# A change to a kernel

A Trainium2 kernel in Tile. Each change is traced through the code before it is run; then its result is given, and at the end why.

## The inputs

From the reference program:

~~~python
D_MODEL = 1024
BATCH = 1
SEQ = 512
DEPTH = 2
GRID_W = 64
CTX_LEN = 256
EPS = 1e-6
D_LRU = D_MODEL // 4
LRU_HEADS = 4
LRU_HEAD_DIM = D_LRU // LRU_HEADS
CONV_W = 4
LRU_C = 8.0
MLA_V = 64
MLA_NOPE = 64
MLA_ROPE = 32
MLA_QK = MLA_NOPE + MLA_ROPE
D_MLA = D_MODEL // 2
MLA_HEADS = D_MLA // MLA_V
Q_RANK = 3 * D_MODEL // 8
KV_RANK = D_MODEL // 4
ROPE_FREQS = MLA_ROPE // 4
ROPE_BASE = 10000.0
D_POOL = D_MODEL // 4
POOL_WINDOWS = (2, 4, 8, 16)
POOL_GROUPS = len(POOL_WINDOWS)
POOL_GROUP_DIM = D_POOL // POOL_GROUPS
D_MIX = D_LRU + D_MLA + D_POOL
IN_SPLITS = (D_LRU, 2 * D_LRU, 2 * D_LRU + Q_RANK, 2 * D_LRU + Q_RANK + KV_RANK,
             2 * D_LRU + Q_RANK + KV_RANK + MLA_ROPE)
D_IN = IN_SPLITS[-1] + D_POOL
D_FF = 4 * D_MODEL
Q_BLOCK = 128
kernel_name = "hybrid_rglru_mla_pool_diffusion_block"
F32 = jnp.float32
~~~

The reference program's inputs, by name, type and shape:

~~~text
x: float32 [1, 512, 1024]
c: float32 [1, 1024]
ctx: float32 [1, 256, 1024]
c_ctx: float32 [1024]
w_mod: float32 [2, 1024, 6144]
b_mod: float32 [2, 6144]
g_norm1: float32 [2, 1024]
g_norm2: float32 [2, 1024]
w_in: float32 [2, 1024, 1440]
conv_w: float32 [2, 4, 256]
conv_b: float32 [2, 256]
lru_w_a: float32 [2, 2, 4, 64, 64]
lru_b_a: float32 [2, 2, 256]
lru_w_x: float32 [2, 2, 4, 64, 64]
lru_b_x: float32 [2, 2, 256]
lru_lambda: float32 [2, 2, 256]
g_q_lat: float32 [2, 384]
w_uq: float32 [2, 384, 768]
g_kv_lat: float32 [2, 256]
w_ukv: float32 [2, 256, 1024]
g_qn: float32 [2, 96]
g_kn: float32 [2, 96]
w_pool: float32 [2, 4, 64, 64]
pool_scale: float32 [2, 256]
w_out: float32 [2, 1024, 1024]
w_ff1: float32 [2, 1024, 4096]
w_ff2: float32 [2, 4096, 1024]
~~~

## The kernel

This version passes the check below. Parts that the changes do not touch are left out, as marked.

~~~python
from contextlib import ExitStack
import numpy as np
import concourse.bass as bass
import concourse.tile as tile
from concourse import mybir
from concourse._compat import with_exitstack
F32 = mybir.dt.float32
F32R = mybir.dt.float32r
I32 = mybir.dt.int32
BF16 = mybir.dt.bfloat16
AF = mybir.ActivationFunctionType
ALU = mybir.AluOpType
AX = mybir.AxisListType
D = 1024
L = 512
C = 256
T = L + C
# ... lines 18 to 20 left out
DEPTH = 2
# ... lines 22 to 26 left out
ROPE_BASE = 10000.0
HEADS = 8
NPAIR = HEADS // 2
Q_RANK, KV_RANK = 384, 256
WINDOWS = (2, 4, 8, 16)
# ... lines 32 to 45 stand in the diff
    "tb0 zkr f1 q0 de1 ka0 de0 q1 qz0 ro0 KP0 f1 qz1 q2 sc0 KS0 sc1 KB0 lg0 qz2 QP0 VA0 QP1 lg1 gz0 qe0 lo0 gz1 "
    "QS0 KD0 lo1 VA1 S0 KP1 QS1 S1 S2 KS1 S3 S4 X0 KB1 X1 F0 S5 S6 f1 S7 QP3 QP2 S8 KD1 QS3 X2 S9 QS2 KP2 S10 F1 "
    "S11 f1 F2 S12 X3 KS2 S13 X4 F3 S14 X5 S15 X6 F4 S16 F5 X7 QP5 S17 f1 KB2 F6 S18 S19 S20 QP4 S21 F7 X8 S22 "
    "QS4 VA2 F8 KD2 S23 KP3 VA3 S24 QS5 X9 f1 KS3 S25 X10 S26 S27 F9 X11 F10 F11 S28 E0 X12 S29 S30 QP7 S31 X13 "
    "E1 KB3 F12 f1 S32 S33 QP6 E2 S34 S35 X14 F13 QS6 X15 KD3 S36 E3 S37 E4 F14 f1 F15 S38 QS7 f1 X16 S39 E5 X17 "
# ... lines 51 to 58 left out
PLACE = {
    "xc.h": "vg", "xc.l": "vg", "mx.h": "vg", "mx.l": "vv", "lat.h": "vs", "lat.l": "vg", "q.h": "ss", "q.l": "gg",
    "y.h": "sv", "y.l": "vg", "ye.h": "gs", "ye.l": "vv", "key.m": "vg", "key.h": "vv", "key.l": "gg",
    "scan.m": "gg", "out.a": "gv", "out.m": "gv", "rope.m": "gg", "lat.a": "gg", "sq.a": "gg", "conv": "ss",
    "pv.c": "ss", "v.c": "sv", "t.c0": "ss", "t.c1": "ss", "t.c2": "ss", "t.c3": "ss", "gate.m": "gv", "p.n": "gg",
    "kx.0": "ss", "kx.1": "sv", "z.0": "sv", "z.1": "vv", "ql.h": "sg", "mod.c": "ss", "pw.h": "ss", "kx.r": "ss",
    "mix.m": "gv", "mix.s": "gg", "pool": "gv",
}
EARLY, LATE = (0, 1, 6, 7), (2, 3, 4, 5)
# ... lines 68 to 70 left out
def block_names():
    names = []
    for l in range(DEPTH):
        names += [(l, "mod", g, n, kk) for g in range(3) for n in range(4) for kk in range(4)
                  if not by_rows(l, g, n // 2)]
        names += [(l, "modt", j) for j in range(48) if by_rows(l, j // 16, j // 8 % 2)]
        names += [(l, "in", m) for m in MIX_TILES]
# ... lines 78 to 85 stand in the diff
PRM = {}
_n = 0
for _name, _w in (("g1", 8), ("g2", 8), ("cw", 8), ("cb", 2), ("ba", 4), ("bx", 4), ("lam", 4), ("gq", 3), ("gkv", 2),
                  ("gq_n", 1), ("gk", 1), ("gkr", 1), ("ps", 2), ("bm", 48)):
    PRM[_name] = (_n, _w)
# ... lines 91 to 94 left out
class Weights:
    def __init__(self, K, order, loads, splits):
        self.K, self.order, self.loads, self.splits = K, order, loads, splits
        self.at = self.loaded = self.split = 0
        self.raw, self.parts = {}, {}
        self.asked = []
    def advance(self, at):
        K, nc = self.K, self.K.nc
        while self.loaded < min(len(self.order), at + 1 + self.loads):
            name = self.order[self.loaded]
            raw = K.rawp.tile([128, 1024], F32, tag="raw", name="raw")
            K.load(raw, K.wb[BLOCK_AT[name]])
            self.raw[name] = raw
# ... lines 108 to 113 stand in the diff
                nc.scalar.copy(hi, raw)
                r3, h3 = (t.rearrange("p (k m) -> p k m", k=KD)[:, :, 0:64] for t in (raw, hi))
                nc.vector.tensor_tensor(h3, r3, h3.bitcast(F32), ALU.subtract)
                self.parts[name] = (hi,)
                self.split += 1
                continue
            lo = K.wp.tile([128, 1024], F32R, tag="w", name="wlo")
            nc.scalar.copy(hi, raw)
            nc.vector.tensor_tensor(lo, raw, hi.bitcast(F32), ALU.subtract)
            self.parts[name] = (hi, lo)
            self.split += 1
    def get(self, name):
        if self.order is None:
            self.asked.append(name)
            return (FAKE,) if name[2:] == ("kr",) else (FAKE, FAKE)
        assert self.order[self.at] == name, (self.order[self.at], name)
# ... lines 130 to 135 stand in the diff
    def __call__(self, *a, **k):
        return self
    def __getitem__(self, i):
        return self
    def __enter__(self):
        return self
    def __exit__(self, *a):
        return False
FAKE = Fake()
# ... lines 145 to 151 stand in the diff
        self.layer = 0
        self.stage_name, self.before, self.within = None, [], []
    def slot(self, name, dt=F32):
        tag = "f" if name in FLOW[self.layer].split() else "s"
        return self.sp.tile([128, W], dt, tag=tag, name=name, bufs=NFLOW if tag == "f" else NSLOT)
    def tiny(self, n, name="ty", tag="ty"):
        return self.tp.tile([128, n], F32, tag=tag, name=name, bufs=16)
    def psA(self, name="pa"):
        return self.pp.tile([128, 1024], F32, tag="A", name=name, bufs=2)
    def psB(self, name="pb"):
        return self.pp.tile([128, 512], F32, tag="B", name=name, bufs=4)
    def par(self, l, name, i=0):
        at, w = PRM[name]
# ... lines 165 to 169 left out
    def tt(self, what, out, a, b, op):
# ... lines 171 to 186 left out
    def mm3(self, lhs, rhs, segs, first, last):
        nc = self.nc
        (lh, ll), (rh, rl) = lhs, rhs
        passes = ((lh, rh), (lh, rl), (ll, rh))
        for i, (a, b) in enumerate(passes):
            for ps, ca, cb in segs:
                nc.tensor.matmul(ps, lhsT=a[:, ca], rhs=b[:, cb],
                                 start=first and i == 0, stop=last and i == 2)
    def split(self, name, src, n):
        hi, lo = self.slot(name + "h", F32R), self.slot(name + "l", F32R)
# ... lines 197 to 204 left out
        self.fn(y, ln, AF.Exp, scale=-0.5)
# ... lines 206 to 224 left out
    def load(self, out, in_):
        ins = self.nc.sync.dma_start(out=out, in_=in_)
        if self.w.order is not None:
            self.tc.keep_in_program_order(ins)
# ... lines 229 to 234 left out
        self.before, self.within = self.within[-8:], []
# ... lines 236 to 247 left out
    def run_fill(self, n=1):
        for _ in range(n):
            if self.fill:
                self.fill.pop(0)()
    def consts(self):
        nc, cp = self.nc, self.cp
# ... lines 254 to 274 left out
        at = l * NPRM + PRM["lam"][0]
# ... lines 276 to 294 left out
    def mod_block(self, l, g, n, kk):
        nc = self.nc
        hi, lo = self.w.get((l, "mod", g, n, kk))
        if kk == 0:
            self.modps = self.psB("modps")
        ps = self.modps
# ... lines 301 to 304 left out
        if kk == 3:
            row = self.slot("row")
# ... lines 307 to 315 left out
            if (l, g) not in self.mod:
                self.mod[l, g] = self.cp.tile([128, 32], F32, name=f"mod{l}_{g}")
            m = self.mod[l, g].rearrange("p (v j) -> p v j", v=2)[:, :, n * 4:n * 4 + 4]
            nc.vector.tensor_tensor(m, p4[:, 0], t, ALU.add)
    def mod_rows(self, todo):
        nc = self.nc
        raw, acc = {}, {}
        items = [(l, g, h * 8 + i) for l, g, h in todo for i in range(8)]
        def load(at):
            l, g, i = items[at]
            raw[at] = self.rawp.tile([128, 1024], F32, tag="raw", name="modraw")
            self.load(raw[at], self.wb[BLOCK_AT[l, "modt", g * 16 + i]])
        def item(at):
            if self.cb is None:
                self.cb = [self.wp.tile([128, 1024], F32, tag="w", name=f"cb{v}") for v in range(2)]
                for v, c in enumerate(self.cb):
                    self.load(c, self.cd[v:v + 1, :].to_broadcast([128, 1024]))
            if at == 0:
                load(0)
            if at + 1 < len(items):
                load(at + 1)
            l, g, i = items[at]
# ... lines 338 to 344 stand in the diff
            if i % 8 == 7:
                h = slice(i - 7, i + 1)
                p0 = l * NPRM + PRM["bm"][0] + g * 16 + i - 7
                b = self.prm[:, p0:p0 + 8].unsqueeze(1).to_broadcast([128, 2, 8])
                if (l, g) not in self.mod:
                    self.mod[l, g] = self.cp.tile([128, 32], F32, name=f"mod{l}_{g}")
                m = [t.rearrange("p (v j) -> p v j", v=2)[:, :, h] for t in (self.mod[l, g], acc[l, g])]
                nc.vector.tensor_tensor(m[0], m[1], b, ALU.add)
        return [lambda at=at: item(at) for at in range(len(items))]
    def norm_scale(self, l, which):
        nc = self.nc
        g, lo = ((0, 8) if which == 1 else (2, 0))
        sc = self.mod[l, g].rearrange("p (v j) -> p v j", v=2)[:, :, lo:lo + 8]
        at = l * NPRM + PRM[f"g{which}"][0]
        gn = self.prm[:, at:at + 8].unsqueeze(1).to_broadcast([128, 2, 8])
        s = self.cp.tile([128, 2, 8], F32, name=f"s{l}_{which}")
        nc.vector.scalar_tensor_tensor(s, sc, 1.0, gn, ALU.add, ALU.mult)
        gs, ls = ((0, 0) if which == 1 else (1, 8))
        sh = self.mod[l, gs].rearrange("p (v j) -> p v j", v=2)[:, :, ls:ls + 8]
        return s, sh
    def square(self, k, x, n, pool=False):
        nc = self.nc
        def sq_of(o):
            if pool:
                nc.gpsimd.tensor_tensor(o[:, 0:n], x[:, 0:n], x[:, 0:n], ALU.mult)
            else:
                nc.scalar.activation(o[:, 0:n], x[:, 0:n], AF.Square)
        if k == 0:
            self.acc = self.slot("acc")
            sq_of(self.acc)
        else:
            sq = self.slot("sq")
            sq_of(sq)
            add = nc.vector if k == KD - 1 else self.at("sq.a")
            add.tensor_tensor(self.acc[:, 0:n], self.acc[:, 0:n], sq[:, 0:n], ALU.add)
    def scaled(self, k, x, s, sh, ctx):
        nc = self.nc
        hi, lo = self.slot("xh", F32R), self.slot("xl", F32R)
        if sh is not None:
            nc.gpsimd.tensor_copy(hi[:, L:CTX], sh[:, :, k])
            nc.gpsimd.tensor_tensor(lo[:, L:CTX], sh[:, :, k], hi[:, L:CTX].bitcast(F32), ALU.subtract)
        for v, a, b, e in ((0, 0, 0, L),) + (((1, L, CTX, C),) if ctx else ()):
            sc = s[:, v, k:k + 1]
            nc.scalar.activation(hi[:, b:b + e], x[:, a:a + e], AF.Copy, scale=sc)
            nc.vector.scalar_tensor_tensor(lo[:, b:b + e], x[:, a:a + e], sc, hi[:, b:b + e].bitcast(F32),
                                           ALU.mult, ALU.subtract)
        return hi, lo
# ... lines 392 to 394 left out
        for tt in range(nt):
            o = at + tt * step
            nc.tensor.matmul(ps[:, o:o + n], lhsT=sq[:, tt * 128:(tt + 1) * 128], rhs=cols, start=first, stop=last)
    def norm_sums(self, ctx):
        nc = self.nc
        nt = 6 if ctx else 4
        ps = self.psB("nsum")
        self.token_sums(self.acc, self.ones, ps, 0, 1, nt, True, True)
        v = self.tiny(nt)
        nc.vector.tensor_scalar(v, ps[:, 0:nt], 1.0 / D, EPS, ALU.mult, ALU.add)
        return self.rsqrt(v, nt)
    def spread(self, r, nt):
        nc = self.nc
        out = []
        for a, b in ((0, 4), (4, nt)):
            if b <= a:
                continue
            ps = self.psB("spread")
            for tt in range(a, b):
                nc.tensor.transpose(ps[:, (tt - a) * 128:(tt - a + 1) * 128],
                                    r[:, tt:tt + 1].to_broadcast([128, 128]), self.ident)
            out.append(ps)
        return out
    def norm_spread(self, r, ctx):
        nc = self.nc
        ps = self.spread(r, 6 if ctx else 4)
        rb = self.slot("rb")
        nc.gpsimd.memset(rb[:, L:CTX], 1.0)
        nc.scalar.copy(rb[:, 0:L], ps[0])
# ... lines 424 to 438 stand in the diff
                for i in range(2):
                    for p, c in segs:
                        self.nc.tensor.matmul(p, lhsT=wk[0], rhs=xs[k][i][:, c], start=k == 0 and i == 0,
                                         stop=k == KD - 1 and i == 1)
                continue
            self.mm3(wk, xs[k], [(p, slice(0, 128), c) for p, c in segs], k == 0, k == KD - 1)
    def scaled_out(self, ps, ctx, name="t"):
        nc = self.nc
        t = self.slot(name)
        n = TG if ctx else CTX
        o = 0 if ctx else 256
        nc.vector.tensor_tensor(t[:, 0:n], ps[:, o:o + n], self.rb[:, 0:n], ALU.mult)
        return t
    def biased(self, t, dst, ctx, func=AF.Identity):
        nc = self.nc
        nc.scalar.activation(dst[0], t[:, 0:L], func, bias=t[:, L:L + 1])
        if ctx:
            nc.scalar.activation(dst[1], t[:, CTX:TG], func, bias=t[:, L + 1:L + 2])
    def in_tile(self, l, m, ctx, hook=None):
        w = self.w.get((l, "in", m))
        ps = self.psA("inps")
# ... lines 460 to 468 left out
    def lru_conv(self, l, i, t):
        nc = self.nc
        xp = self.slot("lxp")
# ... lines 472 to 485 left out
    def lru_gates(self, l, i, xc, xcs, w):
        nc = self.nc
        st = []
        for d in range(2):
# ... lines 490 to 501 left out
            th = self.slot("th")
# ... lines 503 to 506 left out
    def lru_decay(self, l, i, st):
        nc = self.nc
        for s in st:
            d, r, ig, th = s
            cl, _ = self.cl[l]
            self.fn(r[:, 0:T], r[:, 0:T], AF.Exp, scale=cl[:, d * 2 + i:d * 2 + i + 1])
            a2 = self.slot("a2")
# ... lines 514 to 517 left out
        for d, a, ig, th in st:
            self.fn(th[:, 0:T], th[:, 0:T], AF.Sqrt)
        hs = []
        for d, a, ig, th in st:
# ... lines 522 to 540 left out
    def pool_mix(self, l, i, ps, ctx):
# ... lines 542 to 544 left out
        for v in range(2 if ctx else 1):
# ... lines 546 to 552 left out
            inv = self.slot("inv")
            self.load(inv[:, 0:e], self.tbl[1 + i, :, (L if v else 0):(T if v else L)])
            def step(src, lo, hi, s, p0):
                o = self.slot("ps2")
                self.tt("pool", o[p0:128, lo:hi], src[p0:128, lo - s:hi - s], src[p0:128, lo + s:hi + s], ALU.add)
                return o
# ... lines 559 to 574 left out
        ps = self.psA("plps")
        if i == 0:
            raw = self.rawp.tile([128, 1024], F32, tag="raw", name="pwraw")
# ... lines 578 to 596 left out
        ps = self.psB("lsum")
        n = nt * 128
        acc = None
# ... lines 600 to 618 left out
        hi, lo = self.slot("qlh", F32R), self.slot("qll", F32R)
# ... lines 620 to 649 left out
        sq = self.slot("krsq")
        nc.scalar.activation(sq[:, 0:T], z[:, 0:T], AF.Square)
        self.tt("rope.m", z[:, 0:T], z[:, 0:T], tk[:, 0:T], ALU.mult)
        ps = self.psB("krs")
# ... lines 654 to 656 left out
        ks = [self.slot("kx") for _ in range(2)]
# ... lines 658 to 665 left out
        ps = self.psA("vps")
        for tt in range(3):
# ... lines 668 to 681 left out
        sq = self.slot("knsq")
# ... lines 683 to 695 left out
        ps = self.psB("kns")
        for tt in range(6):
# ... lines 698 to 727 left out
        qf, sq = self.slot("qf"), self.slot("qsq")
# ... lines 729 to 740 left out
        ps = self.psB("qs")
# ... lines 742 to 756 left out
        self.mm3(q, k, [(p, cq, c) for p, c in segs], True, True)
# ... lines 758 to 770 left out
        pieces = (((0, 2), (2, 4), (4, 6)) if keys == T else ((0, 2),))
# ... lines 772 to 790 left out
        ps = self.psB("pv")
# ... lines 792 to 801 left out
        other = slice(0, 64) if odd else slice(64, 128)
# ... lines 803 to 808 left out
        X, self.xs, w, ps = [], [], [], [None, None]
# ... lines 810 to 842 left out
        self.rb = self.norm_spread(r, True)
# ... lines 844 to 847 left out
        sh = self.mod[0, 0].rearrange("p (v j) -> p j v", v=2)[:, 0:8, :]
# ... lines 849 to 866 left out
        row = self.slot("row")
# ... lines 868 to 875 left out
    def mixer(self, l):
        nc = self.nc
        self.layer = l
        last = l == DEPTH - 1
        ctx = not last
        n = T if ctx else L
        nt = 6 if ctx else 4
        ps, z, xc, xcs, mixed, gates, hs, ts = {}, {}, {}, {}, {}, {}, {}, {}
        vt, wp, st, qn, ys, soft, pts, one = {}, {}, {}, {}, {}, {}, {}, {}
        seq = [(h, j) for h in range(HEADS) for j in ((0, 1, 2) if ctx else (0, 1))]
        def tile_in(name):
# ... lines 887 to 891 left out
            hook = None
            if name == "lx1":
                def hook():
                    self.rb = self.norm_spread(one["r"], True)
# ... lines 896 to 899 left out
        def bias(i):
            if l == 0:
                self.first_bias(*one["first"])
        def out(i):
            if l:
                ts[i] = self.scaled_out(ps.pop(f"lx{i}"), True)
# ... lines 906 to 912 left out
        def gate(i):
# ... lines 914 to 974 left out
        def fill(k):
            if not last:
                self.run_fill(k)
        parts, wo, pss = {}, {}, {}
        segs = [(slice(0, 512), slice(0, 512)), (slice(512, T), slice(512, T))][:2 if ctx else 1]
        streams = ((0, 0, L), (1, L, C))[:2 if ctx else 1]
        def y_part(k):
            if k not in parts:
                if k in LATE:
                    y = ys.pop(k - 2)
                else:
                    y = self.slot("yback")
                    self.load(y[:, 0:n], self.yd[l, k % 6 + (k > 5) * 2, :, 0:n])
                parts[k] = self.split("y" if k in LATE else "ye", y, n)
            return parts[k]
        def project(h, m, ks):
            half = (EARLY, LATE)[h]
            if (h, m) not in pss:
                if m % 2 == 0:
                    wo[h] = self.w.get((l, "out", h, m // 2))
                pss[h, m] = self.psA("wo"), wo[h]
            acc, w = pss[h, m]
            for k in ks:
# ... lines 998 to 1005 stand in the diff
            for v, a, e in streams:
# ... lines 1007 to 1016 stand in the diff
                 "po": pool_out, "de": decay, "ro": rope, "qz": q_z, "qe": q_eps, "gz": gelu_z, "sc": scan, "lo": lru_out,
                 "KP": keys, "KS": key_sums, "KB": key_scale, "KD": key_done, "QP": query, "QS": query_scale,
                 "VA": values, "S": score, "X": turn, "F": weigh, "E": early, "L": late, "f": fill}
        for token in ORDER[l].split():
            if token in MIX_TILES:
                tile_in(token)
            elif token[0] == "z":
                wide_z(token[1:])
            else:
# ... lines 1026 to 1121 stand in the diff
            for kk in range(4):
                items.append(lambda nn=nn, kk=kk: self.mod_block(l, g, nn, kk))
        return items
    def run(self):
        nc = self.nc
        self.mod, self.cl, self.cb = {}, {}, None
        self.consts()
        for g in (1, 2):
            self.fill += self.mod_items(0, g)
# ... lines 1131 to 1144 stand in the diff
@with_exitstack
def hybrid_backbone_kernel(ctx: ExitStack, tc, *args):
# ... lines 1147 to 1153 stand in the diff
    pp = ctx.enter_context(tc.tile_pool(name="ps", bufs=2, space=bass.MemoryType.PSUM))
    dp = ctx.enter_context(tc.tile_pool(name="dram", bufs=1, space=bass.MemoryType.DRAM))
    xd = dp.tile([KD, 128, L], F32, name="xd")
    yd = dp.tile([DEPTH, 4, 128, T], F32, name="yd")
# ... lines 1158 to 1164 stand in the diff
    pos = np.arange(L)
    axes = np.stack([(pos // GRID_W), (pos % GRID_W)]).astype(np.float32)
    freqs = np.power(np.float32(ROPE_BASE), -np.arange(FREQS, dtype=np.float32) / np.float32(FREQS)).astype(np.float32)
    ang = (axes[:, None, :] * freqs[None, :, None]).astype(np.float32)
    cos, sin = np.cos(ang), np.sin(ang)
# ... lines 1170 to 1176 left out
    tbl[0, 0:64], tbl[0, 64:96], tbl[0, 96:128] = 1.0, cc, ss
    for i, w in enumerate(WINDOWS):
        for a, e in ((0, L), (L, C)):
# ... lines 1180 to 1193 left out
def _rows(w, k):
    kk, m = w.shape
    return w.reshape(k, 128, m).transpose(1, 0, 2).reshape(128, k * m)
def _layout(i):
    wb = np.zeros((len(BLOCKS), 128, 1024), np.float32)
    prm = np.zeros((128, DEPTH * NPRM), np.float32)
    pw = np.zeros((DEPTH, 128, 256), np.float32)
    for l in range(DEPTH):
# ... lines 1202 to 1210 left out
        for m in MIX_TILES:
# ... lines 1212 to 1217 left out
            wb[BLOCK_AT[l, "in", m]] = _rows(cols, KD)
        gate = wb[BLOCK_AT[l, "gate"]]
        for d in range(2):
            for g, name in enumerate(("lru_w_a", "lru_w_x")):
                for h in range(4):
                    at = ((d * 2 + g) * 2 + h // 2) * 128 + (h % 2) * 64
                    gate[(h % 2) * 64:(h % 2) * 64 + 64, at:at + 64] = i[name][l, d, h]
        ukv = i["w_ukv"][l].reshape(KV_RANK, HEADS, 128)
        wb[BLOCK_AT[l, "v"]] = _rows(np.ascontiguousarray(ukv[:, :, 64:]).reshape(KV_RANK, 512), 2)
        uq = i["w_uq"][l].reshape(Q_RANK, HEADS, QK)
        for p in range(NPAIR):
            e, o = uq[:, 2 * p], uq[:, 2 * p + 1]
            b = wb[BLOCK_AT[l, "pair", p]]
            b[:, 0:384] = _rows(np.concatenate([e, e[:, NOPE:][:, SWAP]], axis=1), 3)
            b[:, 384:768] = _rows(np.concatenate([o, o[:, NOPE:][:, SWAP]], axis=1), 3)
            b[:, 768:] = _rows(np.concatenate([ukv[:, 2 * p, :64], ukv[:, 2 * p + 1, :64]], axis=1), 2)
        for h, ks in enumerate((EARLY, LATE)):
# ... lines 1235 to 1247 stand in the diff
        def put(name, a):
            at, w = PRM[name]
            prm[:, l * NPRM + at:l * NPRM + at + w] = a.reshape(w, 128).T
        put("g1", i["g_norm1"][l])
        put("g2", i["g_norm2"][l])
# ... lines 1253 to 1265 left out
    x0 = np.zeros((KD, 128, T), np.float32)
    x0[:, :, :L] = i["x"][0].T.reshape(KD, 128, L)
    x0[:, :, L:] = i["ctx"][0].T.reshape(KD, 128, C)
    cvec = np.stack([i["c"][0].reshape(KD, 128), i["c_ctx"].reshape(KD, 128)], axis=-1).transpose(1, 0, 2).reshape(128, 16)
    tbl, cst = _tables()
    return [("x0", x0), ("wb", wb), ("pw", pw), ("prm", prm), ("cst", cst), ("tbl", tbl),
            ("cvec", np.ascontiguousarray(cvec))]
def kernel(**inputs):
    import concourse.bacc as _bacc
# ... lines 1275 to 1281 stand in the diff
        args.append(nc.dram_tensor(f"in_{name}_dram", a.shape, _mybir.dt.from_np(a.dtype), kind="ExternalInput").ap())
    args.append(nc.dram_tensor("out_0_dram", (KD, 128, L), F32, kind="ExternalOutput").ap())
    with _tile.TileContext(nc, schedule_with_timeline_sim=True) as tc:
        hybrid_backbone_kernel(tc, *args)
    r = _run(nc, [arrays], core_ids=[0])
    got = r.results[0]["out_0_dram"]
    return np.ascontiguousarray(got.reshape(1, D, L).transpose(0, 2, 1))
~~~

## The check

Each version is built for the chip and then run in the instruction-level simulator with its race detector on. The run must end, and the outputs must be finite and agree with the reference within bounds. A version can fail by a data race, a semaphore race, a deadlock, NaN or inf, wrong values, a read of memory that it has not written, or a refusal by the build. The simulator fills memory that was never written with NaN and refuses most reads of bytes that still belong to an earlier tile. Tile gives a tile its slot at its first write; tiles of one tag take their slots in the order in which the code first writes them, while other ready work may be reordered; a deadlock over slots is found when the kernel is built.

## Change 1, to the kernel above

~~~diff
--- before.py
+++ after.py
@@ -32,14 +32,18 @@
 D_FF = 4096
 KD = D // 128
 W = 776
-GF = 8
 NSK = 5
 FLOW = (
-    "a2 acc gate hh hl inv knsq latn lsq mix p ps2 pth ptl pvt qlh qll rb t th u yh ylru z",
-    "a2 gate hh hl latn lsq lxp mxl p ps2 pth ptl pvt qlh qll row sq t th u yl ylru z",
+    "a2 acc gate inv knsq latn lsq mix p ps2 pth ptl pvt qlh qll rb t th u yh ylru z xz ya yb rr hz yo tt",
+    "a2 gate latn lsq lxp mxl p ps2 pth ptl pvt qlh qll row sq t th u yl ylru z xz ya yb rr hz yo tt",
 )
 NSLOT, NFLOW = 29, 18
-NGF = D_FF // 128 // GF
+NCH = D_FF // 128
+UNITS = NCH // 2
+UG = 2
+NGROUP = UNITS // UG
+KORD = tuple(j + h * KD // 2 for j in range(KD // 2) for h in range(2))
+FIRST, LATER = (1, 6, 5, 2, 7), (3, 4)
 MIX_TILES = ("lx0", "lx1", "pu0", "pu1", "kv0", "kv1", "kr", "q0", "q1", "q2", "lg0", "lg1")
 ORDER = (
     "lx0 lx1 ot1 f2 bi0 ot0 pu0 cv0 cv1 pm0 f1 pu1 ga0 f2 kv0 f4 po0 f1 pm1 kv1 zkv0 zkv1 f4 ga1 kr po1 f1 kn0 "
@@ -78,8 +82,8 @@
         names += [(l, "gate"), (l, "v")]
         names += [(l, "pair", p) for p in range(NPAIR)]
         names += [(l, "out", h, j) for h in range(2) for j in range(KD // 2)]
-        names += [(l, "ff1", c) for c in range(D_FF // 128)]
-        names += [(l, "ff2", g, m) for g in range(NGF) for m in range(KD)]
+        names += [(l, "ff1", c) for c in range(NCH)]
+        names += [(l, "ff2", g, q, h) for g in range(NGROUP) for q in range(KD // 4) for h in range(2)]
     return names
 BLOCKS = block_names()
 BLOCK_AT = {n: i for i, n in enumerate(BLOCKS)}
@@ -108,6 +112,9 @@
             self.loaded += 1
         while self.split < min(len(self.order), at + 1 + self.splits):
             name = self.order[self.split]
+            if name[1] in ("ff1", "ff2"):
+                self.split += 1
+                continue
             raw = self.raw.pop(name)
             hi = K.wp.tile([128, 1024], F32R, tag="w", name="whi")
             if name[2:] == ("kr",):
@@ -130,6 +137,14 @@
         self.advance(self.at)
         self.at += 1
         return self.parts.pop(name)
+    def get_raw(self, name):
+        if self.order is None:
+            self.asked.append(name)
+            return FAKE
+        assert self.order[self.at] == name, (self.order[self.at], name)
+        self.advance(self.at)
+        self.at += 1
+        return self.raw.pop(name)
 class Fake:
     def __getattr__(self, name):
         return self
@@ -145,7 +160,7 @@
 class Kernel:
     def __init__(self, tc, args, pools, order):
         self.tc, self.nc = tc, tc.nc
-        (self.x0, self.wb, self.pw, self.prm_d, self.cst_d, self.tbl, self.cvec, self.out, self.xd, self.yd, self.kd, self.xp, self.cd) = args
+        (self.x0, self.wb, self.pw, self.prm_d, self.cst_d, self.tbl, self.cvec, self.out, self.xd, self.yd, self.kd, self.xp, self.cd, self.xf, self.hd) = args
         (self.cp, self.sp, self.rawp, self.wp, self.tp, self.rowp, self.pp) = pools
         self.w = Weights(self, order, 3, 2)
         self.fill = []
@@ -338,7 +353,7 @@
             if (l, g) not in acc:
                 acc[l, g] = self.cp.tile([128, 32], F32, name=f"modr{l}_{g}")
             r = raw.pop(at)
-            junk = self.sp.tile([128, 1024], BF16, tag="s", name="junk", bufs=NSLOT)
+            junk = self.sp.tile([128, 1024], BF16, tag="f", name="junk", bufs=NFLOW)
             for v, c in enumerate(self.cb):
                 nc.vector.scalar_tensor_tensor(junk, r, 1.0, c, ALU.mult, ALU.mult,
                                                accum_out=acc[l, g][:, v * 16 + i:v * 16 + i + 1])
@@ -424,15 +439,15 @@
         if ctx:
             nc.scalar.copy(rb[:, CTX:TG], ps[1][:, 0:C])
         return rb
-    def gemm_mod(self, ps, w, xs, ctx, hook=None, ks=range(KD), shift=True):
+    def gemm_mod(self, ps, w, xs, ctx, hook=None, ks=KORD, shift=True):
         if ctx and not shift:
             segs = [(ps[:, 0:512], slice(0, 512)), (ps[:, CTX:TG], slice(CTX, TG))]
         elif ctx:
             segs = [(ps[:, 0:512], slice(0, 512)), (ps[:, 512:TG], slice(512, TG))]
         else:
             segs = [(ps[:, 256:512], slice(0, 256)), (ps[:, 512:CTX + 256], slice(256, CTX))]
-        for k in ks:
-            if k == 4 and hook:
+        for at, k in enumerate(ks):
+            if at == 4 and hook:
                 hook()
             wk = [t[:, k * 128:(k + 1) * 128] for t in w]
             if len(wk) == 1:
@@ -998,8 +1013,9 @@
                 i = m % 2 * 4 + half.index(k)
                 wk = [t[:, i * 128:(i + 1) * 128] for t in w]
                 self.mm3(wk, y_part(k), [(acc[:, a], slice(0, 128), b) for a, b in segs], k == half[0], k == half[-1])
-        def add_to(h, m, src):
-            acc, _ = pss.pop((h, m))
+        def add_to(h, i, src):
+            acc, _ = pss.pop((h, i))
+            m = KORD[i]
             x = self.slot("xo")
             self.load(x[:, 0:n], src[m, :, 0:n])
             gate = self.mod[l, 1].rearrange("p (v j) -> p v j", v=2)
@@ -1007,10 +1023,10 @@
                 nc.vector.scalar_tensor_tensor(x[:, a:a + e], acc[:, a:a + e], gate[:, v, m:m + 1], x[:, a:a + e],
                                                ALU.mult, ALU.add)
             return x
-        def early(m):
-            project(0, m, EARLY)
-            x = add_to(0, m, self.x0 if l == 0 else self.xd)
-            nc.gpsimd.dma_start(out=self.xp[l, m, :, 0:n], in_=x[:, 0:n])
+        def early(i):
+            project(0, i, EARLY)
+            x = add_to(0, i, self.x0 if l == 0 else self.xd)
+            nc.gpsimd.dma_start(out=self.xp[l, KORD[i], :, 0:n], in_=x[:, 0:n])
         def late(m):
             project(1, m, LATE[:-1])
         steps = {"bi": bias, "ot": out, "cv": conv, "tb": tables, "pm": pool, "ga": gate, "kn": kv_norm, "ka": kv_apply,
@@ -1026,96 +1042,14 @@
                 name = token.rstrip("0123456789")
                 steps[name](int(token[len(name):]))
         fill(len(self.fill))
-        s, sh = self.norm_scale(l, 2)
-        self.X, self.xs2 = [None] * KD, [None] * KD
-        for m in range(KD):
-            if m == 0:
+        ff = self.ff = FeedForward(self, l)
+        for i in range(KD):
+            if i == 0:
                 for j in [j for h, j in pss]:
                     project(1, j, LATE[-1:])
-            elif (1, m) not in pss:
-                project(1, m, LATE)
-            self.X[m] = add_to(1, m, self.xp[l])
-            self.xs2[m] = self.scaled(m, self.X[m], s, sh, ctx)
-            self.square(m, self.X[m], n)
-    def ffn(self, l):
-        nc = self.nc
-        last = l == DEPTH - 1
-        ctx = not last
-        n = T if ctx else L
-        nch = D_FF // 128
-        hid = {}
-        fills = len(self.fill)
-        done = [0, 0]
-        total = nch + NGF * KD - 10
-        def fl():
-            done[0] += 1
-            want = min(fills, fills * done[0] // total)
-            while done[1] < want:
-                self.run_fill()
-                done[1] += 1
-        def ff1_mm(c, hook=None):
-            w = self.w.get((l, "ff1", c))
-            ps = self.psA("f1")
-            self.gemm_mod(ps, w, self.xs2, ctx, hook)
-            return ps
-        def ff1_out(c, ps):
-            t = self.scaled_out(ps, ctx, "tf")
-            r = self.slot("r")
-            self.biased(t, (r[:, 0:L], r[:, L:T]), ctx, AF.Relu)
-            hi, lo = self.slot("hh", F32R), self.slot("hl", F32R)
-            nc.scalar.activation(hi[:, 0:n], r[:, 0:n], AF.Square)
-            nc.vector.tensor_tensor(r[:, 0:n], r[:, 0:n], r[:, 0:n], ALU.mult)
-            nc.vector.tensor_tensor(lo[:, 0:n], r[:, 0:n], hi[:, 0:n].bitcast(F32), ALU.subtract)
-            hid[c] = (hi, lo)
-        def ff1(c):
-            ff1_out(c, ff1_mm(c))
-            fl()
-        def ff2(g, m):
-            w = self.w.get((l, "ff2", g, m))
-            ps = self.psA("f2")
-            segs = [(ps[:, 0:512], slice(0, 128), slice(0, 512))]
-            if ctx:
-                segs.append((ps[:, 512:T], slice(0, 128), slice(512, T)))
-            for j in range(GF):
-                wk = [t[:, j * 128:(j + 1) * 128] for t in w]
-                self.mm3(wk, hid[g * GF + j], segs, j == 0, j == GF - 1)
-            x = self.X[m]
-            mod = self.mod[l, 2].rearrange("p (v j) -> p v j", v=2)
-            for v, a, e in ((0, 0, L), (1, L, C))[:2 if ctx else 1]:
-                nc.vector.scalar_tensor_tensor(x[:, a:a + e], ps[:, a:a + e], mod[:, v, 8 + m:9 + m], x[:, a:a + e],
-                                               ALU.mult, ALU.add)
-            fl()
-        ps0 = ff1_mm(0)
-        r = self.norm_sums(ctx)
-        def hook():
-            self.rb = self.norm_spread(r, ctx)
-        ps1 = ff1_mm(1, hook)
-        ff1_out(0, ps0)
-        ff1_out(1, ps1)
-        for g in range(NGF):
-            for j in range(2 if g == 0 else 1, GF):
-                ff1(g * GF + j)
-            if g + 1 < NGF:
-                ff1((g + 1) * GF)
-            if g + 1 == NGF and not last:
-                self.run_fill(len(self.fill))
-                s, sh = self.norm_scale(l + 1, 1)
-                self.xs = [None] * KD
-            while g == 0 and not last and done[1] < 8:
-                self.run_fill()
-                done[1] += 1
-            for m in range(KD):
-                ff2(g, m)
-                if g + 1 == NGF:
-                    x = self.X[m]
-                    if last:
-                        nc.sync.dma_start(out=self.out[m], in_=x[:, 0:L])
-                    else:
-                        self.xs[m] = self.scaled(m, x, s, sh, True)
-                        self.square(m, x, T)
-                        nc.gpsimd.dma_start(out=self.xd[m], in_=x[:, 0:L])
-            for j in range(GF):
-                hid.pop(g * GF + j)
+            elif (1, i) not in pss:
+                project(1, i, LATE)
+            ff.stream(i, add_to(1, i, self.xp[l]))
     def mod_items(self, l, g):
         items = []
         for nn in (nn for nn in range(4) if not by_rows(l, g, nn // 2)):
@@ -1131,14 +1065,270 @@
         self.fill += self.mod_rows([(0, g, h) for g in (1, 2) for h in range(2) if (g, h) != (2, 1) and by_rows(0, g, h)])
         self.mixer(0)
         self.fill += self.mod_rows([(0, 2, 1)] + [(1, g, h) for g in range(3) for h in range(2)])
-        self.ffn(0)
+        self.ff.run()
         self.mixer(1)
-        self.ffn(1)
+        self.ff.run()
+class FeedForward:
+    def __init__(self, K, l):
+        self.K, self.nc, self.l = K, K.nc, l
+        self.last = l == DEPTH - 1
+        self.ctx = not self.last
+        self.n = T if self.ctx else L
+        self.nh = self.n // 2
+        self.n1 = self.nh + 2
+        self.s, self.sh = K.norm_scale(l, 2)
+        self.xq = [None] * (KD // 2)
+        self.z, self.hq, self.y = {}, {}, {}
+        self.rb = None
+        self.pieces = lambda g: [(0, self.nh, 0, 0), (self.nh + g, L - self.nh, 0, self.nh)] + (
+            [(L + g, C, 1, L)] if self.ctx else [])
+        nc = self.nc
+        self.low_w = {1: nc.vector, 2: nc.vector, 4: nc.vector, 5: nc.gpsimd, 6: nc.gpsimd, 7: nc.gpsimd, 3: nc.gpsimd}
+        self.low_q = {1: nc.vector, 2: nc.vector, 3: nc.vector, 5: nc.gpsimd, 6: nc.gpsimd, 7: nc.gpsimd, 4: nc.gpsimd}
+        self.jobs = [Hidden(self, u) for u in range(UNITS)]
+        self.jobs += [Output(self, g, m) for g in range(NGROUP) for m in range(KD // 2)]
+    def parts(self, hi, lo, src, eng):
+        self.nc.scalar.copy(hi, src)
+        eng.tensor_tensor(lo, src, hi.bitcast(F32), ALU.subtract)
+    def stream_ops(self, name, blocks, n, q):
+        nc, sub = self.nc, ALU.subtract
+        t = {}
+        def new(*p):
+            s = self.K.slot("tt")
+            for i, k in enumerate(p):
+                t[k] = s[:, i * n:(i + 1) * n]
+        def part(p, src=None):
+            q[p] = self.K.slot(name, F32R)
+            self.parts(q[p][:, 0:n], q[p][:, n:2 * n], t[p] if src is None else src, self.low_q[p])
+        def sums():
+            b11, b12, b21, b22 = blocks()
+            new(5, 6)
+            new(7, 4)
+            nc.gpsimd.tensor_tensor(t[5], b12, b11, sub)
+            nc.gpsimd.tensor_tensor(t[6], b22, t[5], sub)
+            nc.gpsimd.tensor_tensor(t[4], b21, t[6], sub)
+            part(6)
+        def third():
+            _, b12, _, b22 = blocks()
+            nc.gpsimd.tensor_tensor(t[7], b22, b12, sub)
+            part(7)
+        return [lambda: part(1, blocks()[0]), sums, lambda: part(5), lambda: part(2, blocks()[2]), third,
+                lambda: part(3, blocks()[3]), lambda: part(4)]
+    def weight_ops(self, names, w):
+        nc, K = self.nc, self.K
+        a, t = [], {}
+        def pair(*ps):
+            s = K.rawp.tile([128, 1024], F32, tag="raw", name="ws")
+            for i, p in enumerate(ps):
+                t[p] = s[:, i * 512:(i + 1) * 512]
+        def part(p, src=None):
+            w[p] = K.wp.tile([128, 1024], F32R, tag="w", name="wo")
+            self.parts(w[p][:, 0:512], w[p][:, 512:1024], t[p] if src is None else src, self.low_w[p])
+        def begin():
+            for name in names:
+                r = K.w.get_raw(name)
+                a.extend([r[:, 0:512], r[:, 512:1024]])
+            part(1, a[0])
+        def sums():
+            pair(5, 6)
+            nc.gpsimd.tensor_tensor(t[5], a[2], a[3], ALU.add)
+            nc.gpsimd.tensor_tensor(t[6], t[5], a[0], ALU.subtract)
+            part(6)
+        def third():
+            pair(7, 3)
+            nc.gpsimd.tensor_tensor(t[7], a[0], a[2], ALU.subtract)
+            nc.gpsimd.tensor_tensor(t[3], a[1], t[6], ALU.subtract)
+            part(7)
+        return [begin, sums, lambda: part(5), lambda: part(2, a[1]), third, lambda: part(3), lambda: part(4, a[3])]
+    def product(self, ps, p, lhs, rhs, n, start):
+        for i, ((wh, wl), q) in enumerate(zip(lhs, rhs)):
+            xh, xl = q[p][:, 0:n], q[p][:, n:2 * n]
+            for j, (a, b) in enumerate(((wh, xh), (wh, xl), (wl, xh))):
+                self.nc.tensor.matmul(ps, lhsT=a, rhs=b, start=start and i == 0 and j == 0,
+                                      stop=p in (2, 3, 4) and i == len(rhs) - 1 and j == 2)
+    def stream(self, i, x):
+        K, nc = self.K, self.nc
+        m = KORD[i]
+        if i == 0:
+            self.head = list(self.jobs[0].prep)
+        nc.gpsimd.dma_start(out=K.xf[self.l, m, :, 0:self.n], in_=x[:, 0:self.n])
+        z = self.z[m] = K.slot("xz")
+        for c, e, v, t in self.pieces(2):
+            nc.scalar.activation(z[:, c:c + e], x[:, t:t + e], AF.Copy, scale=self.s[:, v, m:m + 1])
+        gap = z[:, 0:2 * self.n1].rearrange("p (h c) -> p h c", h=2)[:, :, self.nh:self.n1]
+        nc.gpsimd.tensor_copy(gap, self.sh[:, :, m].unsqueeze(1).to_broadcast([128, 2, 2]))
+        K.square(m, x, self.n)
+        if i % 2:
+            j = i // 2
+            n1 = self.n1
+            z1, z2 = self.z.pop(j), self.z.pop(j + KD // 2)
+            q = self.xq[j] = {}
+            for step in self.stream_ops("xq", lambda: (z1[:, 0:n1], z1[:, n1:2 * n1], z2[:, 0:n1], z2[:, n1:2 * n1]), n1, q):
+                step()
+        if i >= KD - 2:
+            for step in self.head[:4 if i == KD - 2 else None]:
+                step()
+            del self.head[:4]
+    def norm_spread(self, r):
+        K, nc = self.K, self.nc
+        ps = K.spread(r, self.n // 128)
+        rb = K.slot("rb")
+        gap = rb[:, 0:2 * self.n1].rearrange("p (h c) -> p h c", h=2)[:, :, self.nh:self.n1]
+        nc.gpsimd.memset(gap, 1.0)
+        for c, e, v, t in self.pieces(2):
+            nc.scalar.copy(rb[:, c:c + e], ps[v][:, t - v * L:t - v * L + e])
+        self.rb = rb
+    def run(self):
+        K = self.K
+        fills, ran, ticks = len(K.fill), 0, 0
+        total = 7 * UNITS - 14
+        prev = None
+        for i, job in enumerate(self.jobs + [None]):
+            nxt = list(self.jobs[i + 1].prep) if i + 1 < len(self.jobs) else []
+            seq = [(job, p) for p in (FIRST if i else (1, 5, 6, 2, 7))] if job else []
+            late = [(prev, p) for p in LATER] if prev else []
+            seq = seq[:1] + late + seq[1:]
+            for at, (jb, p) in enumerate(seq):
+                jb.do(p)
+                if i == 0 and p == 6:
+                    r = K.norm_sums(self.ctx)
+                if i == 0 and p == 7:
+                    self.norm_spread(r)
+                upto = -(-len(nxt) // (len(seq) - at))
+                for step in nxt[:upto]:
+                    step()
+                del nxt[:upto]
+                ticks += 1
+                while ran < min(fills, -(-fills * ticks // total)):
+                    K.run_fill()
+                    ran += 1
+            prev = job
+class Hidden:
+    def __init__(self, ff, u):
+        self.ff, self.u, self.w = ff, u, {}
+        self.prep = ff.weight_ops([(ff.l, "ff1", c) for c in (u, u + UNITS)], self.w)
+    def do(self, p):
+        ff, K, nc = self.ff, self.ff.K, self.ff.nc
+        n = ff.n1
+        if p == 1:
+            self.bank = K.psA("f1")
+            self.ya, self.yb = K.slot("ya"), K.slot("yb")
+        b1, b3 = self.bank[:, 0:n], self.bank[:, 512:512 + n]
+        if p == 2:
+            self.other = K.psB("f1")
+        ps = {2: self.other[:, 0:n] if p == 2 else None, 5: b3, 3: b3}.get(p, b1)
+        lhs = [(self.w[p][:, k * 128:(k + 1) * 128], self.w[p][:, 512 + k * 128:512 + (k + 1) * 128]) for k in range(4)]
+        ff.product(ps, p, lhs, ff.xq, n, p in (1, 2, 5))
+        half = slice(0, n), slice(n, 2 * n)
+        if p == 1:
+            nc.scalar.copy(self.ya[:, half[0]], ps)
+        elif p == 6:
+            nc.scalar.copy(self.ya[:, half[1]], ps)
+        elif p == 5:
+            nc.scalar.copy(self.yb[:, half[1]], ps)
+        elif p == 2:
+            nc.vector.tensor_tensor(self.ya[:, half[0]], ps, self.ya[:, half[0]], ALU.add)
+        elif p == 7:
+            nc.vector.tensor_tensor(self.yb[:, half[1]], ps, self.yb[:, half[1]], ALU.add)
+        elif p == 3:
+            nc.vector.tensor_tensor(self.ya[:, half[1]], ps, self.ya[:, half[1]], ALU.add)
+            nc.gpsimd.tensor_tensor(self.ya[:, 0:2 * n], self.ya[:, 0:2 * n], ff.rb[:, 0:2 * n], ALU.mult)
+            self.out(self.u, self.ya)
+        else:
+            nc.vector.tensor_tensor(self.yb[:, half[0]], ps, ff.rb[:, half[0]], ALU.mult)
+            nc.gpsimd.tensor_tensor(self.yb[:, half[1]], self.yb[:, half[1]], ff.rb[:, half[1]], ALU.mult)
+            self.out(self.u + UNITS, self.yb)
+    def out(self, c, y):
+        ff, K, nc = self.ff, self.ff.K, self.ff.nc
+        r = K.slot("rr")
+        for at, e, v, t in ff.pieces(2):
+            nc.scalar.activation(r[:, t:t + e], y[:, at:at + e], AF.Relu, bias=y[:, ff.nh + v:ff.nh + v + 1])
+        nc.scalar.activation(r[:, 0:ff.n], r[:, 0:ff.n], AF.Square)
+        nc.scalar.dma_start(out=K.hd[ff.l, c, :, 0:ff.n], in_=r[:, 0:ff.n])
+class Output:
+    def __init__(self, ff, g, m):
+        self.ff, self.g, self.m = ff, g, m
+        self.prep = []
+        if m % 2 == 0:
+            self.w = {}
+            self.prep += ff.weight_ops([(ff.l, "ff2", g, m // 2, h) for h in range(2)], self.w)
+        else:
+            self.w = ff.jobs_w
+        ff.jobs_w = self.w
+        if g == 0 and m == 0:
+            self.prep = sum((self.hidden(u) for u in range(UG)), []) + self.prep
+        at = g if m == 0 and g else g + 1
+        if m == 1 and at < NGROUP:
+            ff.steps = sum((self.hidden(at * UG + u) for u in range(UG)), [])
+        if (m or g) and at < NGROUP:
+            k = -(-len(ff.steps) // (4 - (m - 1) % 4))
+            self.prep = self.prep + ff.steps[:k]
+            ff.steps = ff.steps[k:]
+    def hidden(self, u):
+        ff, K = self.ff, self.ff.K
+        n, nh = ff.n, ff.nh
+        h = []
+        def load():
+            for c in (u, u + UNITS):
+                t = K.slot("hz")
+                K.load(t[:, 0:n], K.hd[ff.l, c, :, 0:n])
+                h.extend([t[:, 0:nh], t[:, nh:n]])
+        q = ff.hq[u] = {}
+        return [load] + ff.stream_ops("hq", lambda: h, nh, q)
+    def do(self, p):
+        ff, K, nc = self.ff, self.ff.K, self.ff.nc
+        n, g, m = ff.nh, self.g, self.m
+        if p == 1:
+            self.bank = K.psA("f2")
+            if g == 0:
+                ff.y[m], ff.y[m + 4] = K.slot("yo"), K.slot("yo")
+            if g == NGROUP - 1:
+                self.x = {}
+                for k in (m, m + 4):
+                    self.x[k] = K.slot("xo")
+                    K.load(self.x[k][:, 0:ff.n], K.xf[ff.l, k, :, 0:ff.n])
+        b1, b3 = self.bank[:, 0:n], self.bank[:, 512:512 + n]
+        if p == 2:
+            self.other = K.psB("f2")
+        ps = {2: self.other[:, 0:n] if p == 2 else None, 5: b3, 3: b3}.get(p, b1)
+        lhs = []
+        for t in range(UG):
+            c = (m % 2 * UG + t) * 128
+            lhs.append((self.w[p][:, c:c + 128], self.w[p][:, 512 + c:512 + c + 128]))
+        ff.product(ps, p, lhs, [ff.hq[g * UG + t] for t in range(UG)], n, p in (1, 2, 5))
+        a, b = slice(0, n), slice(n, 2 * n)
+        y, o = {1: (m, a), 6: (m, b), 7: (m + 4, b), 5: (m + 4, b), 2: (m, a), 4: (m + 4, a), 3: (m, b)}[p]
+        y = ff.y[y][:, o]
+        if g == 0 and p in (1, 6, 5, 4):
+            nc.scalar.copy(y, ps)
+        else:
+            nc.vector.tensor_tensor(y, ps, y, ALU.add)
+        if g == NGROUP - 1 and p == 4:
+            self.finish()
+    def finish(self):
+        ff, K, nc = self.ff, self.ff.K, self.ff.nc
+        l = ff.l
+        gate = K.mod[l, 2].rearrange("p (v j) -> p v j", v=2)
+        if self.m == 0 and not ff.last:
+            K.run_fill(len(K.fill))
+            K.s1, K.sh1 = K.norm_scale(l + 1, 1)
+            K.xs = [None] * KD
+        for k in (self.m, self.m + 4):
+            x, y = self.x[k], ff.y[k]
+            for v, a, e in ((0, 0, L), (1, L, C))[:2 if ff.ctx else 1]:
+                nc.vector.scalar_tensor_tensor(x[:, a:a + e], y[:, a:a + e], gate[:, v, 8 + k:9 + k], x[:, a:a + e],
+                                               ALU.mult, ALU.add)
+            if ff.last:
+                nc.sync.dma_start(out=K.out[k], in_=x[:, 0:L])
+            else:
+                K.xs[k] = K.scaled(k, x, K.s1, K.sh1, True)
+                K.square(k, x, T)
+                nc.gpsimd.dma_start(out=K.xd[k], in_=x[:, 0:L])
 _ORDER = None
 def weight_order():
     global _ORDER
     if _ORDER is None:
-        k = Kernel(FAKE, (FAKE,) * 13, (FAKE,) * 7, None)
+        k = Kernel(FAKE, (FAKE,) * 15, (FAKE,) * 7, None)
         k.run()
         _ORDER = k.w.asked
     return _ORDER
@@ -1147,7 +1337,7 @@
     nc = tc.nc
     cp = ctx.enter_context(tc.tile_pool(name="const", bufs=1))
     sp = ctx.enter_context(tc.tile_pool(name="slots", bufs=47))
-    rawp = ctx.enter_context(tc.tile_pool(name="raw", bufs=4))
+    rawp = ctx.enter_context(tc.tile_pool(name="raw", bufs=6))
     wp = ctx.enter_context(tc.tile_pool(name="wts", bufs=10))
     tp = ctx.enter_context(tc.tile_pool(name="tiny", bufs=32))
     rowp = ctx.enter_context(tc.tile_pool(name="rows", bufs=2))
@@ -1158,7 +1348,9 @@
     kd = dp.tile([DEPTH, NPAIR, 2, T], F32, name="kd")
     xp = dp.tile([DEPTH, KD, 128, T], F32, name="xp")
     cd = dp.tile([2, D], F32, name="cd")
-    k = Kernel(tc, args + (xd, yd, kd, xp, cd), (cp, sp, rawp, wp, tp, rowp, pp), weight_order())
+    xf = dp.tile([DEPTH, KD, 128, T], F32, name="xf")
+    hd = dp.tile([DEPTH, NCH, 128, T], F32, name="hd")
+    k = Kernel(tc, args + (xd, yd, kd, xp, cd, xf, hd), (cp, sp, rawp, wp, tp, rowp, pp), weight_order())
     k.run()
 def _tables():
     tbl = np.zeros((3, 128, T), np.float32)
@@ -1235,13 +1427,14 @@
             rows = np.concatenate([i["w_out"][l][k * 128:(k + 1) * 128] for k in ks])
             for j in range(KD // 2):
                 wb[BLOCK_AT[l, "out", h, j]] = np.concatenate(
-                    [_rows(rows[:, m * 128:(m + 1) * 128], 4) for m in (2 * j, 2 * j + 1)], axis=1)
+                    [_rows(rows[:, m * 128:(m + 1) * 128], 4) for m in KORD[2 * j:2 * j + 2]], axis=1)
         for c in range(D_FF // 128):
             wb[BLOCK_AT[l, "ff1", c]] = _rows(i["w_ff1"][l][:, c * 128:(c + 1) * 128], KD)
-        for g in range(NGF):
-            for m in range(KD):
-                wb[BLOCK_AT[l, "ff2", g, m]] = _rows(
-                    i["w_ff2"][l][g * GF * 128:(g + 1) * GF * 128, m * 128:(m + 1) * 128], GF)
+        w2 = i["w_ff2"][l].reshape(2, NGROUP, UG, 128, 2, 2, 2, 128)
+        for g in range(NGROUP):
+            for q in range(2):
+                for h in range(2):
+                    wb[BLOCK_AT[l, "ff2", g, q, h]] = w2[:, g, :, :, h, q].transpose(2, 0, 3, 1, 4).reshape(128, 1024)
         for g in range(4):
             p0, c0 = (g % 2) * 64, (g // 2) * 128 + (g % 2) * 64
             pw[l, p0:p0 + 64, c0:c0 + 64] = i["w_pool"][l, g]
@@ -1275,7 +1468,7 @@
     import concourse.tile as _tile
     from concourse import mybir as _mybir
     from concourse.bass_utils import run_bass_kernel_spmd as _run
-    nc = _bacc.Bacc("TRN2", target_bir_lowering=False, num_devices=1)
+    nc = _bacc.Bacc("TRN2", target_bir_lowering=False, num_devices=1, dynamic_dma_scratch_size=8192)
     arrays, args = {}, []
     for name, a in _layout({k: np.asarray(v) for k, v in inputs.items()}):
         arrays[f"in_{name}_dram"] = a
~~~

### Trace

1. The hunks, in order.
- Constants: `GF` and `NGF` go. `NCH` = 32, `UNITS` = 16, `UG` = 2, `NGROUP` = 8, `KORD` = (0,4,1,5,2,6,3,7). `xz ya yb rr hz yo tt` join tag "f"; `xq`, `hq`, `xo` fall to tag "s".
- `block_names`: ff2 blocks become (g, q, h), 32 per layer.
- `advance`: ff1 and ff2 names are not split; their raw tile stays in `self.raw`.
- `get_raw`: hands out that raw tile.
- `Kernel.__init__`: DRAM tiles `xf`, `hd`; `Weights(self, order, 3, 2)` is unchanged.
- `junk` moves to tag "f".
- `gemm_mod` walks `KORD`.
- `add_to` and `early` index through `KORD`.
- `ffn` is replaced by `FeedForward`, `Hidden`, `Output`: seven products per job, PSUM tags "A" and "B", new "ws" tiles in tag "raw", weight parts in tag "w".
- `rawp` goes from 4 to 6 slots; `xf` and `hd` are allocated.
- Host layout of `w_out` and `w_ff2`; DMA scratch 8192.

2. SBUF space. Tag "raw" grows by 2 × 4096 = 8192 B per partition. The Trainium skill, SBUF — State Buffer, puts the descriptor scratch at 16 KiB; the change asks for 8192 B, which returns the same 8192 B. `junk` is 2048 B, below the 3104 B slot. The sizes of the const and row tiles are left out, but the net growth is zero.

3. How far ahead does the loader run in tag "raw"? The loop is `while self.loaded < min(len(self.order), at + 1 + self.loads)` with `loads` = 3, so `advance(a)` loads names up to index a+3. `begin` calls `get_raw` for two names, at a and a+1, so names up to a+4 are loaded.

For `Hidden` 0 of layer 0 the order is ff1 0, 16, 1, 17, 2. Call the tiles R0 to R4. All five loads are written in the code before `part(1, a[0])`. R0 gives `a[0]`, `a[1]`; R1 gives `a[2]`, `a[3]`. R2, R3, R4 are read only by the preparation of `Hidden` 1 and 2. Five of six slots are taken.

4. `sums` calls `pair(5, 6)`: `K.rawp.tile([128, 1024], F32, tag="raw", name="ws")`. This tile, S1, is first written by `t[5] = a[2] + a[3]` and takes the sixth slot. `third` calls `pair(7, 3)`, tile S2, the seventh of the tag. Can any slot come free before S2's first write?
- R0: `tensor_tensor(t[7], a[0], a[2], subtract)` and `tensor_tensor(t[3], a[1], t[6], subtract)` read it, and both write S2.
- R1: `a[2]` is read by the `t[7]` line, which writes S2.
- S1: `t[6]` is read by the `t[3]` line, which writes S2.
- R2, R3: their readers include `sums` and `third` of `Hidden` 1, which write "ws" tiles that come after S2 in the tag's order.
- R4: the same, for `Hidden` 2.

Every holder is released only after a write to S2 or to a later tile of the tag. S2 gets its slot at its first write, and no slot is free. Reordering cannot help: tiles of one tag are first written in code order, so R2 to R4 cannot be held back behind S2. Seven tiles must be live in six slots, which is a cycle.

5. Does the count agree with the passing code? There, `get` at a loads up to a+3 and splits up to a+2; a split pops the raw tile and needs no other raw slot, so 4 slots were ample. The new code keeps two current tiles, three ahead and two "ws" tiles: 2 + 3 + 2 = 7 against `bufs=6`. A middle job has the same shape: names up to a+2 are already loaded, `begin` adds a+3 and a+4. `modraw` tiles from the fills only add to the load. The first place is `stream(7, ...)` of layer 0, where `self.head` runs `third`; `stream(6, ...)` ran `begin`, `sums`, `part(5)`, `part(2)`.

6. Tag "s", 29 slots. `xq` takes 4 × 7 = 28. In layer 0 at `stream(5)`: 21 `xq`, four `yl`, `xo`, `sq` make 27; the `yl` tiles are released after the last `project`, before the last seven `xq`. In layer 1 `acc` and `rb` are in "s": 28 + `acc` = 29, and `rb` is written after `norm_sums` has read `acc`. At the turn to `Output`, job 15's products 1, 6, 5, 2, 7 release 20 `xq` slots for 14 `hq` tiles. This tag fits.

7. Tag "w", 10 slots. At the last ff2 pair of layer 0, `advance` splits the next two names into 4 tiles before the 7 parts of `Output(7, 2)`. Parts 1, 6, 5, 2, 7, 3 make 10; part 4 waits for part 1, whose last reader is product 1 of `Output(7, 3)`, and that runs before products 3 and 4 of `Output(7, 2)`. No cycle arises here.

8. PSUM. `b1` is columns 0 to n of the "A" tile, `b3` columns 512 to 512 + n, `other` a "B" tile; n is 386 or 258 in `Hidden`, 384 or 256 in `Output`, each within a bank. `start` is set for p in (1, 2, 5), one per bank. The Trainium skill, PSUM — Partial Sum Buffer, says a start clears bits only in the bank that holds the output and that a synchronised read in mid-group is allowed. So p = 5 leaves `b1` intact, and 6, 7, 4 add onto P1. All PSUM readers are ScalarE or VectorE; the GpSimd lines touch `ya`, `yb`, `rb` in SBUF.

9. Algebra. `b1` holds P1, then +P6, +P7, +P4, with `t[4] = b21 - t[6]` carrying the sign. `ya` first half is P1 + P2, second half P1 + P6 + P5 + P3. `yb` second half is P5 + P1 + P6 + P7, first half the final `b1`. These are the four Winograd blocks.

10. First writes. `z` columns 0 to 772 in layer 0: pieces 0:384, 386:514, 514:770, gaps 384:386 and 770:772, all written; `rb` has the same cover. `hd[l, c]` is written by `Hidden.out` before `load` in program order, and `xf[l, m]` by `stream` before `Output.do`. `square` meets k = 0 first both in `KORD` and in `finish`, so `acc` is written before it is added to.

11. Weighing. Steps 6 to 10 close. Steps 3 to 5 give a slot cycle in tag "raw" that holds on every schedule: S2 needs a seventh slot while R0 to R4 and S1 all wait on it. A deadlock over slots is found when the kernel is built, so nothing should run. The forecast is a deadlock at the first `pair(7, 3)` of layer 0.

Verdict before the run: it deadlocks (chance of passing: 5 in 100).

### Result

The version deadlocked.

~~~text
DeadlockException: Deadlock detected!
Tile ws_4973 (needed by I-4974, InstTensorTensor from kernel.py::1139) is waiting for a slot of tag 'raw' of pool 'raw' (bufs=6); all of that tag's slots are held by raw_4635, raw_4744, raw_4849, raw_4889, raw_4891, ws_4896.
If the tiles on a line above must be live at the same time, raise bufs= for their tag or give some of them another tag.
  line 1477, in kernel: with _tile.TileContext(nc, schedule_with_timeline_sim=True) as tc:
~~~

## Trying a fix

Steps 3 to 5 found this fault. `ws_4973` is S2, first written by the `t[7]` line; `raw_4635` and `raw_4744` are likely R0 and R1, `raw_4849`, `raw_4889` and `raw_4891` R2 to R4, and `ws_4896` is S1: six holders against `bufs=6`.

~~~diff
--- before.py
+++ after.py
@@ -1118,8 +1118,4 @@
         nc, K = self.nc, self.K
         a, t = [], {}
-        def pair(*ps):
-            s = K.rawp.tile([128, 1024], F32, tag="raw", name="ws")
-            for i, p in enumerate(ps):
-                t[p] = s[:, i * 512:(i + 1) * 512]
         def part(p, src=None):
             w[p] = K.wp.tile([128, 1024], F32R, tag="w", name="wo")
@@ -1131,11 +1127,11 @@
             part(1, a[0])
         def sums():
-            pair(5, 6)
+            t[5], t[6] = a[2], a[0]
             nc.gpsimd.tensor_tensor(t[5], a[2], a[3], ALU.add)
             nc.gpsimd.tensor_tensor(t[6], t[5], a[0], ALU.subtract)
             part(6)
         def third():
-            pair(7, 3)
-            nc.gpsimd.tensor_tensor(t[7], a[0], a[2], ALU.subtract)
+            t[7], t[3] = a[2], a[1]
+            nc.gpsimd.tensor_tensor(t[7], a[3], t[6], ALU.subtract)
             nc.gpsimd.tensor_tensor(t[3], a[1], t[6], ALU.subtract)
             part(7)
~~~

The sums now overwrite `a[2]`, `a[0]` and `a[1]` after their parts are read; `a[3] - t[6]` equals `a[0] - a[2]` apart from rounding. Demand falls from seven tiles to five, leaving one slot for `modraw`. A second `modraw` must wait until the first is consumed, which needs no later raw tile. Two `cb` tiles also squeeze tag "w", where early products can free slots. A hidden fault further on remains the main risk. Chance of passing: 66 in 100.

The patched version stopped with an error in the simulator.

~~~text
RuntimeError: Attempt to read from psum tensor f1_4983 but that data is in the middle of an accumulation group. 
~~~

### A second try, on top of the first

The run shows that the first try cured the slot deadlock: the build finished, and a second fault that it hid now shows. The message refuses a read of `f1_4983`, likely the "A" tile of `Hidden` 0. `product` sets `stop` only for p in (2, 3, 4), yet `do` reads `b1` after 1, 6 and 7 and `b3` after 5, while those groups are open. `Output.do` makes the same slip. The change's lines in `product` set this off; step 8 allowed such reads by the chip's rule, which this check does not share. The repair tried here closes each group before its read. Setting `stop` alone would leave 6, 7, 4 and 3 adding onto closed groups, so each product becomes a whole group and its sums move to SBUF.

~~~diff
--- before.py
+++ after.py
@@ -1137,10 +1137,10 @@
             part(7)
         return [begin, sums, lambda: part(5), lambda: part(2, a[1]), third, lambda: part(3), lambda: part(4, a[3])]
-    def product(self, ps, p, lhs, rhs, n, start):
+    def product(self, ps, p, lhs, rhs, n):
         for i, ((wh, wl), q) in enumerate(zip(lhs, rhs)):
             xh, xl = q[p][:, 0:n], q[p][:, n:2 * n]
             for j, (a, b) in enumerate(((wh, xh), (wh, xl), (wl, xh))):
-                self.nc.tensor.matmul(ps, lhsT=a, rhs=b, start=start and i == 0 and j == 0,
-                                      stop=p in (2, 3, 4) and i == len(rhs) - 1 and j == 2)
+                self.nc.tensor.matmul(ps, lhsT=a, rhs=b, start=i == 0 and j == 0,
+                                      stop=i == len(rhs) - 1 and j == 2)
     def stream(self, i, x):
         K, nc = self.K, self.nc
@@ -1215,10 +1215,10 @@
         ps = {2: self.other[:, 0:n] if p == 2 else None, 5: b3, 3: b3}.get(p, b1)
         lhs = [(self.w[p][:, k * 128:(k + 1) * 128], self.w[p][:, 512 + k * 128:512 + (k + 1) * 128]) for k in range(4)]
-        ff.product(ps, p, lhs, ff.xq, n, p in (1, 2, 5))
+        ff.product(ps, p, lhs, ff.xq, n)
         half = slice(0, n), slice(n, 2 * n)
         if p == 1:
             nc.scalar.copy(self.ya[:, half[0]], ps)
         elif p == 6:
-            nc.scalar.copy(self.ya[:, half[1]], ps)
+            nc.vector.tensor_tensor(self.ya[:, half[1]], ps, self.ya[:, half[0]], ALU.add)
         elif p == 5:
             nc.scalar.copy(self.yb[:, half[1]], ps)
@@ -1226,5 +1226,7 @@
             nc.vector.tensor_tensor(self.ya[:, half[0]], ps, self.ya[:, half[0]], ALU.add)
         elif p == 7:
-            nc.vector.tensor_tensor(self.yb[:, half[1]], ps, self.yb[:, half[1]], ALU.add)
+            nc.vector.tensor_tensor(self.yb[:, half[0]], ps, self.ya[:, half[1]], ALU.add)
+            nc.gpsimd.tensor_tensor(self.ya[:, half[1]], self.ya[:, half[1]], self.yb[:, half[1]], ALU.add)
+            nc.gpsimd.tensor_tensor(self.yb[:, half[1]], self.yb[:, half[1]], self.yb[:, half[0]], ALU.add)
         elif p == 3:
             nc.vector.tensor_tensor(self.ya[:, half[1]], ps, self.ya[:, half[1]], ALU.add)
@@ -1232,6 +1234,6 @@
             self.out(self.u, self.ya)
         else:
-            nc.vector.tensor_tensor(self.yb[:, half[0]], ps, ff.rb[:, half[0]], ALU.mult)
-            nc.gpsimd.tensor_tensor(self.yb[:, half[1]], self.yb[:, half[1]], ff.rb[:, half[1]], ALU.mult)
+            nc.vector.tensor_tensor(self.yb[:, half[0]], ps, self.yb[:, half[0]], ALU.add)
+            nc.gpsimd.tensor_tensor(self.yb[:, 0:2 * n], self.yb[:, 0:2 * n], ff.rb[:, 0:2 * n], ALU.mult)
             self.out(self.u + UNITS, self.yb)
     def out(self, c, y):
@@ -1292,12 +1294,14 @@
             c = (m % 2 * UG + t) * 128
             lhs.append((self.w[p][:, c:c + 128], self.w[p][:, 512 + c:512 + c + 128]))
-        ff.product(ps, p, lhs, [ff.hq[g * UG + t] for t in range(UG)], n, p in (1, 2, 5))
+        ff.product(ps, p, lhs, [ff.hq[g * UG + t] for t in range(UG)], n)
         a, b = slice(0, n), slice(n, 2 * n)
-        y, o = {1: (m, a), 6: (m, b), 7: (m + 4, b), 5: (m + 4, b), 2: (m, a), 4: (m + 4, a), 3: (m, b)}[p]
-        y = ff.y[y][:, o]
-        if g == 0 and p in (1, 6, 5, 4):
-            nc.scalar.copy(y, ps)
-        else:
-            nc.vector.tensor_tensor(y, ps, y, ALU.add)
+        to = {1: ((m, a), (m, b), (m + 4, a), (m + 4, b)), 6: ((m, b), (m + 4, a), (m + 4, b)),
+              7: ((m + 4, a), (m + 4, b)), 5: ((m, b), (m + 4, b)), 2: ((m, a),), 3: ((m, b),), 4: ((m + 4, a),)}[p]
+        for k, o in to:
+            y = ff.y[k][:, o]
+            if g == 0 and p == 1:
+                nc.scalar.copy(y, ps)
+            else:
+                nc.vector.tensor_tensor(y, ps, y, ALU.add)
         if g == NGROUP - 1 and p == 4:
             self.finish()
~~~

Every product now starts and stops its own group before its reader. In `Hidden`, `yb` first half holds P1 + P6 + P7 until P4 joins, and P5 reaches both second halves; in `Output`, each product is added to every block that needs it. No tile is added. The altered schedule could still bring a slot cycle, and wrong values or a race in parts not yet simulated remain possible, but the algebra closes. Chance of passing: 77 in 100.

The patched version passed the check.

The run confirms that the build no longer deadlocks and that closed groups are read; the patched version was not run on a chip. It cures the deadlock, and the second fault for the check. It gives up summing products in PSUM: an `Output` job now makes 14 accesses to its results instead of 7. A `stop` on every product alone was not run.

## Why change 1 failed

The deciding rule for the slots is Tile's: a tile gets its slot at its first write, in code order within a tag. Before the change, each raw tile that `advance` loaded was popped by its split and needed no further raw slot.

The second rule is the check's: for matmuls written as this kernel's are, the simulator refuses a read of PSUM data whose accumulation group has not yet been stopped. The change read running sums between products of one open group. The printed `mm3` sets its stop on the last pass of the last step, and `gemm_mod` does the same on its one-part path, so before the change a sum read after its last step was a closed one. By the Trainium skill's page PSUM — Partial Sum Buffer, the chip itself allows a synchronised read in the middle of a group, and its `last_mm` flag has no observable effect there.

On a chip. The build stops while the instructions are being ordered, so no program exists and nothing reaches a chip.

The trace in hindsight. Steps 3 to 5 decided the deadlock and hold. Step 8 took the chip's permission for a mid-group read as enough; the first try's run refused such a read, so step 11's "Steps 6 to 10 close" is false for step 8.

To carry over. When a change keeps prefetched tiles unconsumed and allocates scratch tiles in the same pool tag, add current tiles, lookahead and scratch tiles that must be live together, and compare the sum with `bufs`. Where PSUM is read between matmuls, also check that the group is stopped before each read: the check can be stricter than the chip.
